# A change to a kernel

A Trainium2 kernel in Tile for eight cores. Each change is traced through the code before it is run; then its result is given, and at the end why.

## The inputs

From the reference program:

~~~python
D_MODEL = 2048
BATCH = 1
SEQ = 256
DEPTH = 1
ATTN_WIDTH = D_MODEL // 2
CONV_WIDTH = D_MODEL - ATTN_WIDTH
D_MIX = ATTN_WIDTH + CONV_WIDTH
DIFF_HEAD_DIM = 64
N_DIFF_HEADS = ATTN_WIDTH // (2 * DIFF_HEAD_DIM)
CONV_KERNEL = 31
Q_BLOCK = 128
PEER_HEADS = 8
PEER_KEYS = 128
N_EXPERTS = PEER_KEYS * PEER_KEYS
PEER_TOPK = 16
PEER_KEY_DIM = 256
PEER_TOK_BLOCK = 64
EPS = 1e-6
IN_COLS = 3 * ATTN_WIDTH + 2 * CONV_WIDTH
kernel_name = "hybrid_diffattn_conformer_peer_block"
_drawn_inputs = setup_float32
def setup_float32(seed: int = 0) -> dict:
    key = jax.random.key(0)
    ks = jax.random.split(key, 24)
    D = D_MODEL
    f32 = jnp.float32
    nrm = lambda k, shape, s: jax.random.normal(k, shape, f32) * s
    gain = lambda k, shape: 1.0 + nrm(k, shape, 0.05)
    return {
        "x": nrm(ks[0], (BATCH, SEQ, D), 1.0),
        "c": nrm(ks[1], (BATCH, D), 1.0),
        "w_ada": nrm(ks[2], (DEPTH, D, 6 * D), 0.2 * D ** -0.5),
        "b_ada": nrm(ks[3], (DEPTH, 6 * D), 0.01),
        "g_pre_mix": gain(ks[4], (DEPTH, D)),
        "g_post_mix": gain(ks[5], (DEPTH, D)),
        "g_pre_ffn": gain(ks[6], (DEPTH, D)),
        "g_post_ffn": gain(ks[7], (DEPTH, D)),
        "w_in": nrm(ks[8], (DEPTH, D, IN_COLS), D ** -0.5),
        "lambda_q1": nrm(ks[9], (DEPTH, DIFF_HEAD_DIM), 0.1),
        "lambda_k1": nrm(ks[10], (DEPTH, DIFF_HEAD_DIM), 0.1),
        "lambda_q2": nrm(ks[11], (DEPTH, DIFF_HEAD_DIM), 0.1),
        "lambda_k2": nrm(ks[12], (DEPTH, DIFF_HEAD_DIM), 0.1),
        "g_subln": gain(ks[13], (DEPTH, 2 * DIFF_HEAD_DIM)),
        "conv_w": nrm(ks[14], (DEPTH, CONV_KERNEL, CONV_WIDTH), CONV_KERNEL ** -0.5),
        "conv_b": nrm(ks[15], (DEPTH, CONV_WIDTH), 0.01),
        "conv_ln_g": gain(ks[16], (DEPTH, CONV_WIDTH)),
        "conv_ln_b": nrm(ks[17], (DEPTH, CONV_WIDTH), 0.01),
        "w_out": nrm(ks[18], (DEPTH, D_MIX, D), D_MIX ** -0.5),
        "peer_wq": nrm(ks[19], (DEPTH, D, PEER_HEADS * PEER_KEY_DIM), D ** -0.5),
        "peer_k1": nrm(ks[20], (DEPTH, PEER_KEYS, PEER_KEY_DIM // 2), (PEER_KEY_DIM // 2) ** -0.5),
        "peer_k2": nrm(ks[21], (DEPTH, PEER_KEYS, PEER_KEY_DIM // 2), (PEER_KEY_DIM // 2) ** -0.5),
        "peer_u": nrm(ks[22], (DEPTH, N_EXPERTS, D), D ** -0.5),
        "peer_v": nrm(ks[23], (DEPTH, N_EXPERTS, D), (PEER_HEADS * PEER_TOPK) ** -0.5),
    }
def setup_float32(seed=0):
    import zlib
    import numpy as np
    out = dict(_drawn_inputs(seed))
    spreads = {}
    factors = {'g_pre_mix': 3.672,
     'g_post_mix': 4.355,
     'g_post_ffn': 8.0,
     'lambda_q1': 8.0,
     'lambda_k1': 8.0,
     'lambda_k2': 31.777,
     'g_subln': 5.113,
     'conv_b': 8.0,
     'conv_ln_g': 5.733,
     'conv_ln_b': 8.0,
     'lambda_q2': 2.778}
    for name, (base, spread) in spreads.items():
        noise = np.random.default_rng([zlib.crc32(name.encode()), seed]).standard_normal(out[name].shape)
        drawn = base * np.exp(spread * noise) if base else spread * noise
        out[name] = __import__('jax').numpy.asarray(drawn.astype(out[name].dtype))
    for name, factor in factors.items():
        out[name] = (out[name] * factor).astype(out[name].dtype)
    return out
def setup_inputs():
    return {k: jnp.asarray(v).astype(jnp.bfloat16) for k, v in setup_float32(0).items()}
~~~

## The kernel

This version passes the check below.

~~~python
import contextlib
import numpy as np
from concourse import bass, mybir
F32 = mybir.dt.float32
BF = mybir.dt.bfloat16
U32 = mybir.dt.uint32
ACT = mybir.ActivationFunctionType
ALU = mybir.AluOpType
AX = mybir.AxisListType
GROUPS = [list(range(8))]
EPS = 1e-6
LAMBDA_INIT = 0.8 - 0.6 * 1.0
NT = 20
U_MID = 9
V_EARLY = 5
CORES = ("core_a", "core_b", "hbm")
TT = range(2)
def input_shard_spec():
    last2 = (None, CORES)
    return {
        "w_ada": (None, CORES, None),
        "c": last2,
        "g_post_mix": last2,
        "g_pre_ffn": last2,
        "g_post_ffn": last2,
        "conv_w": (None, None, CORES),
        "conv_b": last2,
        "conv_ln_g": last2,
        "conv_ln_b": last2,
        "w_out": (None, None, CORES),
        "peer_wq": (None, None, CORES),
        "peer_u": (None, CORES, None),
        "peer_v": (None, CORES, None),
    }
class Exchange:
    def __init__(self, tc, outs):
        self.ctx = tc.collective(replica_groups=GROUPS, shared_outs=outs, sems=len(outs))
        self.cc = self.ctx.__enter__()
        self.n = 0
    def send(self, out, in_, pattern, form="repeat"):
        sem = self.cc.sems[self.n]
        self.n += 1
        inc = self.cc.remote_dma_broadcast_einops(out, in_, remote_sem=sem, **{form: pattern})
        self.cc.wait_inc(sem, inc, acquire=[out])
    def close(self):
        self.ctx.__exit__(None, None, None)
def kernel(tc, ins, outs):
    nc = tc.nc
    v, s, g, pe, sp = nc.vector, nc.scalar, nc.gpsimd, nc.tensor, nc.sync
    dep = mybir.DependencyInfo(mybir.DependencyClass.Sync, mybir.DependencyReason.DATA)
    bulk = []
    def pace(ins_, depth=2, after=None):
        if len(bulk) >= depth:
            tc.add_manual_dep(ins_.ins, bulk[-depth].ins.name, dep, reason="pace")
        if after is not None:
            tc.add_manual_dep(ins_.ins, after.ins.name, dep, reason="keep the queue clear for an exchange")
        bulk.append(ins_)
    def bulk_load(out, in_, depth=2, after=None):
        pace(sp.dma_start(out=out, in_=in_), depth, after)
    with contextlib.ExitStack() as st:
        K = st.enter_context(tc.sbuf_pool(name="keep", bufs=1))
        W = st.enter_context(tc.sbuf_pool(name="work", bufs=1))
        PS = st.enter_context(tc.psum_pool(name="ps", bufs=2))
        st.enter_context(tc.manual_schedule())
        def u4(shape, dt, name):
            return K.tile(list(shape), dt, name=name, tag="u4", bufs=16)
        def v4(shape, dt, name):
            return K.tile(list(shape), dt, name=name, tag="v4", bufs=9)
        def o4(shape, dt, name):
            return K.tile(list(shape), dt, name=name, tag="o4", bufs=4)
        def w1(name, shape=(128, 256), dt=F32):
            return W.tile(list(shape), dt, name=name, tag="w1", bufs=10)
        def w2(name, shape=(128, 2, 256), dt=F32):
            return W.tile(list(shape), dt, name=name, tag="w2", bufs=5)
        def small(name, n=2, dt=F32):
            return K.tile([128, n], dt, name=name)
        def psum(tag, shape=(128, 512), dt=F32):
            return PS.tile(list(shape), dt, name=tag, bufs={"tr": 2, "mm": 4, "gg": 2}[tag])
        ident_f = K.tile([128, 128], F32, name="ident_f")
        g.memset(ident_f[:], 0.0)
        g.affine_select(out=ident_f[:], in_=ident_f[:], pattern=[[-1, 128]], compare_op=ALU.not_equal,
                        fill=1.0, base=0, channel_multiplier=1)
        rel = K.tile([128, 384], F32, name="rel")
        ks = [slice(0, 128), slice(128, 384)]
        for tt in TT:
            n = 128 * (tt + 1)
            g.iota(rel[:, ks[tt]], pattern=[[1, n]], base=-128 * tt, channel_multiplier=-1,
                   allow_small_or_imprecise_dtypes=True)
            g.affine_select(out=rel[:, ks[tt]], in_=rel[:, ks[tt]], pattern=[[-1, n]], compare_op=ALU.is_ge,
                            fill=-1e30, base=128 * tt, channel_multiplier=1)
        iota16 = small("iota16", 16)
        g.iota(iota16[:], pattern=[[1, 16]], base=0, channel_multiplier=0, allow_small_or_imprecise_dtypes=True)
        iota128 = o4([128, 128, 16], BF, "iota128")
        g.iota(iota128[:], pattern=[[1, 128], [0, 16]], base=0, channel_multiplier=0,
               allow_small_or_imprecise_dtypes=True)
        tokrel = small("tokrel", 16)
        g.iota(tokrel[:], pattern=[[1, 16]], base=0, channel_multiplier=-1, allow_small_or_imprecise_dtypes=True)
        m1g = K.tile([128, 8, 32], F32, name="m1g")
        ex = Exchange(tc, [m1g[:]])
        rowsC = K.tile([2, 128], BF, name="rowsC")
        s.dma_start(out=rowsC[:], in_=ins["c"].rearrange("o (r q) -> (o r) q", q=128))
        rowsA = K.tile([128, 128], BF, name="rowsA")
        rowsB = K.tile([128, 128], BF, name="rowsB")
        v.memset(rowsA[:], 0.0)
        v.memset(rowsB[:], 0.0)
        r128 = lambda ap: ap.rearrange("o (r q) -> (o r) q", q=128)
        ada_v = ins["w_ada"][0].rearrange("(k p) n -> p k n", p=128)
        def ada_load(i, start, tile=v4):
            pair = []
            for k in range(2):
                a = tile([128, 2048], BF, "ada")
                start(out=a[:], in_=ada_v[:, k, 2048 * i : 2048 * (i + 1)])
                pair.append(a)
            return pair
        adaA = [ada_load(i, sp.dma_start) for i in range(2)]
        s.dma_start(out=rowsA[0:32, :], in_=r128(ins["b_ada"][:, 0:4096]))
        s.dma_start(out=rowsA[32:48, :], in_=r128(ins["g_pre_mix"][:, :]))
        x_nat = [u4([128, 2048], BF, "x_nat") for _ in TT]
        for tt in TT:
            sp.dma_start(out=x_nat[tt][:], in_=ins["x"][0, 128 * tt : 128 * tt + 128, :])
        pid = sp.partition_id()
        gpid = g.partition_id()
        g.dma_start(out=rowsB[0:31, :], in_=ins["conv_w"][0])
        g.dma_start(out=rowsB[31:32, :], in_=ins["conv_b"][:, :])
        g.dma_start(out=rowsB[32:33, :], in_=ins["conv_ln_g"][:, :])
        g.dma_start(out=rowsB[33:34, :], in_=ins["conv_ln_b"][:, :])
        g.dma_start(out=rowsB[34:35, :], in_=ins["g_subln"][:, :])
        g.dma_start(out=rowsB[35:37, :], in_=r128(ins["g_post_mix"][:, :]))
        g.dma_start(out=rowsB[37:39, :], in_=r128(ins["g_pre_ffn"][:, :]))
        ident_b = K.tile([128, 128], BF, name="ident_b")
        v.tensor_copy(ident_b[:], ident_f[:])
        ones_f = K.tile([128, 128], F32, name="ones_f")
        v.memset(ones_f[:], 1.0)
        brow = K.tile([1, 4], F32, name="brow")
        v.memset(brow[:], 0.0)
        upad = W.tile([128, 286], F32, name="upad")
        v.memset(upad[:, 0:30], 0.0)
        uhl = W.tile([128, 2, 288], BF, name="uhl")
        v.memset(uhl[:, :, 0:30], 0.0)
        def rsqrt(out, in_, scale, tmp):
            v.tensor_scalar(tmp, in_, scale, EPS, ALU.mult, ALU.add)
            s.activation(tmp, tmp, ACT.Sqrt)
            v.reciprocal(out, tmp)
        def rsqrt_newton(e, out, in_, scale, tmp, eps=EPS):
            yield e.tensor_scalar(in_, in_, scale, eps, ALU.mult, ALU.add)
            yield v.tensor_scalar(out.bitcast(U32), in_.bitcast(U32), 1, None, ALU.logical_shift_right)
            yield v.tensor_scalar(out.bitcast(U32), out.bitcast(U32), -1.0, float(0x5F1FFFF9), ALU.mult, ALU.add)
            for a, b in ((-0.703952253, 1.681913), (-0.5, 1.5)):
                yield e.tensor_tensor(tmp, out, out, ALU.mult)
                yield e.scalar_tensor_tensor(tmp, tmp, a, in_, ALU.mult, ALU.mult)
                yield e.scalar_tensor_tensor(out, tmp, b, out, ALU.add, ALU.mult)
        def bcast(cols, ps):
            for i, c_ in enumerate(cols):
                pe.matmul(ps[:, 128 * i : 128 * i + 128], c_.to_broadcast([128, 128]), ident_f[:], start=True, stop=True)
            return ps
        tp = psum("tr", (128, 2), BF)
        pe.transpose(tp[:], rowsC[:], ident_b[0:2, 0:2])
        cT = small("cT")
        v.tensor_copy(cT[:], tp[:])
        sig = small("sig")
        s.activation(sig[:], cT[:], ACT.Tanh, scale=0.5)
        v.tensor_scalar(sig[:], sig[:], 0.5, 0.5, ALU.mult, ALU.add)
        cs = small("cs")
        v.tensor_tensor(cs[:], sig[:], cT[:], ALU.mult)
        chl = K.tile([128, 2, 2], BF, name="chl")
        v.tensor_copy(chl[:, :, 0], cs[:])
        v.tensor_tensor(chl[:, :, 1], cs[:], chl[:, :, 0], ALU.subtract)
        def ada_mm(ps, cb0, a):
            for cb in range(16):
                for k in range(2):
                    pe.matmul(ps[:, cb0 + cb, :], a[k][:, 128 * cb : 128 * cb + 128], chl[:, k, :],
                              start=(k == 0), stop=(k == 1))
        mp1 = psum("mm", (128, 32, 2))
        ada_mm(mp1, 0, adaA[0])
        tp = psum("tr", (128, 128), BF)
        pe.transpose(tp[:], rowsA[:], ident_b[:])
        vecA = K.tile([128, 64], F32, name="vecA")
        v.tensor_copy(vecA[:], tp[:, 0:64])
        ada_mm(mp1, 16, adaA[1])
        m1p = small("m1p", 32)
        m1r = v.tensor_reduce(m1p[:], mp1[:], AX.X, ALU.add)
        ex.send(m1g[:], m1p[:], "R p f -> S p R f")
        ex.close()
        win = {}
        win_v = ins["w_in"][0].rearrange("(k p) n -> p k n", p=128)
        for j in (4, 3, 0, 1, 2):
            win[j] = v4([128, 16, 128], BF, "win")
            for k in range(0, 16, 8):
                bulk_load(win[j][:, k : k + 8], win_v[:, k : k + 8, bass.ds(pid * 128 + 1024 * j, 128)], after=m1r)
        g.dma_start(out=rowsB[39:41, :], in_=r128(ins["g_post_ffn"][:, :]))
        g.dma_start(
            out=rowsB[41:49, :],
            in_=ins["b_ada"][0, 4096:12288].rearrange("(q n) -> q n", q=4)[:, bass.ds(gpid * 256, 256)]
            .rearrange("q (r n) -> q r n", n=128),
        )
        lamv = K.tile([1, 4, 64], BF, name="lamv")
        for i, n in enumerate(("lambda_q1", "lambda_k1", "lambda_q2", "lambda_k2")):
            g.dma_start(out=lamv[:, i, :], in_=ins[n][:, :])
        tab = nc.inline_tensor(
            np.array([[2.0 ** -(i + 1), 16.0 * i] for i in range(8)], np.float32), name="core_tab"
        )
        g.dma_start(out=brow[:, 1:3], in_=tab[bass.ds(gpid, 1), :])
        ssx = small("ssx")
        def x_square(tt):
            junk = K.tile([128, 2048], BF, name="junk", tag="h2")
            s.activation(junk[:], x_nat[tt][:], ACT.Square, accum_out=ssx[:, tt : tt + 1])
        x_square(0)
        xT = [u4([128, 8, 256], BF, "xT") for _ in range(2)]
        def x_transpose(tt, q, copy):
            tp = psum("tr", (128, 8, 128), BF)
            for i in range(8):
                pe.transpose(tp[:, i, :], x_nat[tt][:, 128 * (8 * q + i) : 128 * (8 * q + i + 1)], ident_b[:])
            copy(xT[q][:, :, 128 * tt : 128 * tt + 128], tp[:])
        x_transpose(0, 0, v.tensor_copy)
        x_transpose(0, 1, s.copy)
        mod1 = small("mod1", 32)
        v.tensor_reduce(mod1[:], m1g[:].rearrange("p r f -> p f r"), AX.X, ALU.add)
        v.tensor_tensor(mod1[:], mod1[:], vecA[:, 0:32], ALU.add)
        gs = small("gs", 16)
        v.scalar_tensor_tensor(gs[:], mod1[:, 16:32], 1.0, vecA[:, 32:48], ALU.add, ALU.mult)
        x_transpose(1, 0, v.tensor_copy)
        hh = K.tile([128, 16, 2, 258], BF, name="hh", tag="b16")
        v.tensor_copy(hh[:, :, 0, 256], mod1[:, 0:16])
        v.tensor_tensor(hh[:, :, 0, 257], mod1[:, 0:16], hh[:, :, 0, 256], ALU.subtract)
        xd = lambda d: xT[d // 8][:, d % 8, :]
        for d in range(16):
            if d == 1:
                x_transpose(1, 1, v.tensor_copy)
            hi, lo, gd = hh[:, d, 0, 0:256], hh[:, d, 1, 0:256], gs[:, d : d + 1]
            if d in (7, 14):
                xg = w1("xg")
                g.tensor_scalar(xg[:], xd(d), gd, None, ALU.mult)
                g.tensor_copy(hi, xg[:])
                g.tensor_tensor(lo, xg[:], hi, ALU.subtract)
            else:
                s.activation(hi, xd(d), ACT.Copy, scale=gd)
                v.scalar_tensor_tensor(lo, xd(d), gd, hi, ALU.mult, ALU.subtract)
        x_square(1)
        rx, rtmp = small("rx"), small("rtmp")
        x_own = K.tile([128, 2, 256], BF, name="x_own")
        sp.dma_start(
            out=x_own[:],
            in_=ins["x"][0].rearrange("(a p) d -> p a d", p=128)[:, :, bass.ds(pid * 256, 256)],
        )
        k12 = K.tile([128, 2, 128], BF, name="k12")
        sp.dma_start(out=k12[:, 0, :], in_=ins["peer_k1"][0])
        sp.dma_start(out=k12[:, 1, :], in_=ins["peer_k2"][0])
        UT, V = {}, {}
        uv, vvw = ins["peer_u"][0], ins["peer_v"][0]
        def u_load(b):
            UT[b] = u4([128, 16, 128], BF, "ut")
            pace(sp.dma_start_transpose(out=UT[b][:], in_=uv[128 * b : 128 * b + 128, :]))
        def v_load(b, **kw):
            V[b] = (u4 if (5 <= b < 11 or b == 15) else v4)([128, 2048], BF, "V")
            bulk_load(V[b][:], vvw[128 * b : 128 * b + 128, :], **kw)
        def w256(name, tile=v4, after=(None, None)):
            out = []
            for i in range(2):
                w_ = tile([128, 8, 256], BF, name)
                bulk_load(w_[:], ins[name][0, 1024 * i : 1024 * i + 1024, :].rearrange("(k p) n -> p k n", p=128),
                          after=after[i])
                out.append(w_)
            return out
        wout = w256("w_out")
        ada2 = [ada_load(i, bulk_load) for i in (2, 3)]
        def proj_t(j, ps=None, ds=range(16)):
            ps = ps or psum("mm", (128, 258))
            for d in ds:
                pe.matmul(ps[:], win[j][:, d, :], hh[:, d, 0, :], start=(d == 0), stop=False, skip_group_check=True)
                pe.matmul(ps[:, 0:256], win[j][:, d, :], hh[:, d, 1, 0:256], start=False, stop=(d == 15), skip_group_check=True)
            return ps
        def evac(ps, name):
            b_ = W.tile([128, 1], F32, name="pb", bufs=5)
            v.tensor_reduce(b_[:], ps[:, 256:258], AX.X, ALU.add)
            t_ = w1(name)
            v.tensor_tensor(t_[:], ps[:, 0:256], rb[:], ALU.mult)
            return t_, b_
        gate_ps = proj_t(4, ds=range(11))
        tp = psum("tr", (128, 128), BF)
        pe.transpose(tp[:], rowsB[:], ident_b[:])
        vec = K.tile([128, 64], F32, name="vec")
        v.tensor_copy(vec[:], tp[:, 0:64])
        proj_t(4, gate_ps, range(11, 16))
        dg = u4([128, 16, 128], BF, "dg"), u4([128, 16, 128], BF, "dg")
        def diag(j, e):
            out, c_ = dg[j // 16][:, j % 16, :], vec[:, j : j + 1]
            if e is s:
                s.activation(out, ident_b[:], ACT.Copy, scale=c_)
            else:
                v.tensor_scalar(out, ident_b[:], c_, None, ALU.mult)
        newton = rsqrt_newton(v, rx[:], ssx[:], 1.0 / 2048, rtmp[:])
        ssq = small("ssq")
        v.tensor_copy(ssq[:], ssx[:])
        for j in range(NT - 6):
            next(newton, None)
            diag(j, v)
        for j in range(NT - 6, NT):
            diag(j, s)
        lp = K.tile([1, 2, 64], F32, name="lp")
        v.tensor_tensor(lp[:], lamv[:, 0:4:2, :], lamv[:, 1:4:2, :], ALU.mult)
        ls = K.tile([1, 2], F32, name="ls")
        v.tensor_reduce(ls[:], lp[:], AX.X, ALU.add)
        a_ps = proj_t(3, ds=range(10))
        rbp = bcast([rx[:, 0:1], rx[:, 1:2]], psum("gg", (128, 256)))
        proj_t(3, a_ps, range(10, 16))
        rb = K.tile([128, 256], F32, name="rb")
        s.copy(rb[:], rbp[:])
        gt_, gb_ = evac(gate_ps, "gt_")
        gbh = small("gbh", 1)
        v.tensor_scalar(gbh[:], gb_[:], 0.5, None, ALU.mult)
        s.activation(gt_[:], gt_[:], ACT.Tanh, scale=0.5, bias=gbh[:])
        s.activation(ls[:], ls[:], ACT.Exp)
        v.tensor_scalar(gt_[:], gt_[:], 0.5, 0.5, ALU.mult, ALU.add)
        at_, ab_ = evac(a_ps, "at_")
        v.scalar_tensor_tensor(upad[:, 30:286], at_[:], ab_[:], gt_[:], ALU.add, ALU.mult)
        v.tensor_copy(uhl[:, 0, 30:286], upad[:, 30:286])
        v.tensor_tensor(uhl[:, 1, 30:286], upad[:, 30:286], uhl[:, 0, 30:286], ALU.subtract)
        v.tensor_scalar(brow[:, 0:1], ls[:, 0:1], ls[:, 1:2], LAMBDA_INIT, ALU.subtract, ALU.add)
        q_ps = proj_t(0)
        ps = psum("tr", (128, 4))
        pe.matmul(ps[:], ones_f[0:1, :], brow[:], start=True, stop=True)
        cps = psum("gg", (128, 256))
        for j in range(NT):
            for hl in range(2):
                pe.matmul(cps[:], dg[j // 16][:, j % 16, :], uhl[:, hl, j : j + 256], start=(j + hl == 0), stop=(j + hl == NT))
        acc = [[w1("acc"), w1("acc")] for _ in range(2)]
        last = [None, None]
        for n, j in enumerate(range(NT, 31)):
            c_ = n % 2
            if n < 2:
                v.tensor_scalar(acc[c_][0][:], upad[:, j : j + 256], vec[:, j : j + 1], vec[:, 31:32] if n == 0 else None,
                                ALU.mult, ALU.add if n == 0 else ALU.bypass)
                last[c_] = acc[c_][0]
            else:
                nxt = acc[c_][(n // 2) % 2]
                v.scalar_tensor_tensor(nxt[:], upad[:, j : j + 256], vec[:, j : j + 1], last[c_][:], ALU.mult, ALU.add)
                last[c_] = nxt
        core = small("core", 4)
        v.tensor_copy(core[:], ps[:])
        neg_lam = small("neg_lam", 1)
        v.tensor_scalar(neg_lam[:], core[:, 0:1], -1.0, None, ALU.mult)
        gsub = small("gsub", 1)
        v.tensor_scalar(gsub[:], vec[:, 34:35], 1.0 - LAMBDA_INIT, None, ALU.mult)
        v.tensor_scalar(rel[:], rel[:], core[:, 1:2], None, ALU.mult)
        v.tensor_tensor(last[0][:], last[0][:], last[1][:], ALU.add)
        qt_, qb_ = evac(q_ps, "qt_")
        qT = qt_
        s.activation(qT[:], qt_[:], ACT.Identity, bias=qb_[:])
        k_ps = proj_t(1, ds=range(5))
        yc = w2("yc")
        v.tensor_tensor(yc[:, 0, :], cps[:], last[0][:], ALU.add)
        s.activation(yc[:, 1, :], yc[:, 0, :], ACT.Square)
        ps = psum("gg", (128, 4))
        for tt in TT:
            for i in range(2):
                pe.matmul(ps[:, 2 * tt + i : 2 * tt + i + 1], yc[:, i, 128 * tt : 128 * tt + 128], ones_f[:, 0:1], start=True, stop=True)
        cst = small("cst", 4)
        cst_i = v.tensor_copy(cst[:], ps[:])
        proj_t(1, k_ps, range(5, 16))
        csg = K.tile([128, 8, 4], F32, name="csg")
        yg = {}
        for src in (1, 0):
            for hl in range(2):
                yg[src, hl] = u4([128, 8, 256], BF, "yg")
        m2g = K.tile([128, 8, 8], F32, name="m2g")
        xsg = K.tile([128, 8, 6], F32, name="xsg")
        h2 = K.tile([128, 2, 2, 8, 256], BF, name="h2", tag="h2")
        ex = Exchange(tc, [csg[:], yg[1, 0][:], yg[1, 1][:], m2g[:], yg[0, 0][:], yg[0, 1][:], xsg[:]] + [h2[:, hl, j] for hl in TT for j in TT])
        ex.send(csg[:], cst[:], "R p f -> S p R f")
        ada2.append(ada_load(4, lambda out, in_: bulk_load(out, in_, after=cst_i)))
        ada2.append(ada_load(5, bulk_load, u4))
        ct = K.tile([128, 2, 2], F32, name="ct")
        v.tensor_reduce(ct[:].rearrange("p a b -> p (a b)"), csg[:].rearrange("p r f -> p f r"), AX.X, ALU.add)
        mean = small("mean")
        v.tensor_scalar(mean[:], ct[:, :, 0], 1.0 / 1024, None, ALU.mult)
        var = small("var")
        v.tensor_tensor(var[:], mean[:], mean[:], ALU.mult)
        v.scalar_tensor_tensor(var[:], ct[:, :, 1], 1.0 / 1024, var[:], ALU.mult, ALU.subtract)
        crs = small("crs")
        newton = rsqrt_newton(v, crs[:], var[:], 1.0, rtmp[:])
        for _ in range(3):
            next(newton)
        kt_, kb_ = evac(k_ps, "kt_")
        kT = kt_
        s.activation(kT[:], kt_[:], ACT.Identity, bias=kb_[:])
        for _ in newton:
            pass
        nmr = small("nmr")
        v.scalar_tensor_tensor(nmr[:], mean[:], -1.0, crs[:], ALU.mult, ALU.mult)
        sps = [psum("gg", (128, 384)), psum("mm", (128, 384))]
        v_ps = proj_t(2, ds=range(5))
        for m in range(2):
            for tt in TT:
                pe.matmul(sps[m][:, ks[tt]], qT[64 * m : 64 * m + 64, 128 * tt : 128 * tt + 128],
                          kT[64 * m : 64 * m + 64, 0 : 128 * (tt + 1)], start=True, stop=True)
        b12 = psum("mm", (128, 2, 256))
        bcast([crs[:, 0:1], crs[:, 1:2]], b12[:, 0, :])
        bcast([nmr[:, 0:1], nmr[:, 1:2]], b12[:, 1, :])
        proj_t(2, v_ps, range(5, 16))
        sc = [w2("sc", (128, 384)) for _ in range(2)]
        mx, z_ = K.tile([128, 2, 2], F32, name="mx"), K.tile([128, 2, 2], F32, name="z_")
        for m in range(2):
            v.scalar_tensor_tensor(sc[m][:], sps[m][:], 0.125, rel[:], ALU.mult, ALU.add)
            for tt in TT:
                v.tensor_reduce(mx[:, tt, m : m + 1], sc[m][:, ks[tt]], AX.X, ALU.max, negate=True)
            for tt in TT:
                s.activation(sc[m][:, ks[tt]], sc[m][:, ks[tt]], ACT.Exp, bias=mx[:, tt, m : m + 1], accum_out=z_[:, tt, m : m + 1])
        yn, ys = w1("yn"), w1("ys")
        v.tensor_tensor(yn[:], yc[:, 0, :], b12[:, 0, :], ALU.mult)
        v.tensor_tensor(yn[:], yn[:], b12[:, 1, :], ALU.add)
        v.tensor_scalar(yn[:], yn[:], vec[:, 32:33], vec[:, 33:34], ALU.mult, ALU.add)
        s.activation(ys[:], yn[:], ACT.Tanh, scale=0.5)
        dummy = K.tile([1, 1], F32, name="dummy")
        s.activation(dummy[:], ones_f[0:1, 0:1], ACT.Sqrt)
        w_, zz = small("w_"), small("zz")
        v.reciprocal(w_[:], z_[:, :, 1])
        v.tensor_scalar(w_[:], w_[:], neg_lam[:], None, ALU.mult)
        v.tensor_tensor(w_[:], w_[:], z_[:, :, 0], ALU.mult)
        for tt in TT:
            v.scalar_tensor_tensor(sc[0][:, ks[tt]], sc[1][:, ks[tt]], w_[:, tt : tt + 1], sc[0][:, ks[tt]], ALU.mult, ALU.add)
        vt_, vb_ = evac(v_ps, "vt_")
        v.tensor_scalar(ys[:], ys[:], 0.5, 0.5, ALU.mult, ALU.add)
        v.tensor_tensor(ys[:], ys[:], yn[:], ALU.mult)
        yhl = {k: K.tile([128, 256], BF, name=f"yhl{k[0]}{k[1]}") for k in yg}
        def send_y(src, y):
            v.tensor_copy(yhl[src, 0][:], y)
            ex.send(yg[src, 0][:], yhl[src, 0][:], "R p t -> S p R t")
            lo = v.tensor_tensor(yhl[src, 1][:], y, yhl[src, 0][:], ALU.subtract)
            ex.send(yg[src, 1][:], yhl[src, 1][:], "R p t -> S p R t")
            return lo
        y1_i = send_y(1, ys[:])
        v.tensor_tensor(zz[:], z_[:, :, 0], z_[:, :, 0], ALU.mult)
        v.tensor_scalar(zz[:], zz[:], EPS, None, ALU.mult)
        mp2 = psum("mm", (128, 64, 2))
        ada_mm(mp2, 0, ada2[0])
        tp = psum("tr", (128, 3, 128))
        for i in range(3):
            pe.transpose(tp[:, i, :], sc[0][:, 128 * i : 128 * i + 128], ident_f[:])
        aT = W.tile([128, 3, 128], F32, name="aT")
        s.copy(aT[:], tp[:])
        s.activation(vt_[:], vt_[:], ACT.Identity, bias=vb_[:])
        ada_mm(mp2, 16, ada2[1])
        tp = psum("tr", (128, 2, 128))
        for tt in TT:
            pe.transpose(tp[:, tt, :], vt_[:, 128 * tt : 128 * tt + 128], ident_f[:])
        vv = w1("vv", (128, 2, 128))
        s.copy(vv[:], tp[:])
        op = psum("gg", (128, 2, 128))
        for tt in TT:
            for kb in range(tt + 1):
                pe.matmul(op[:, tt, :], aT[:, tt + kb, :], vv[:, kb, :], start=(kb == 0), stop=(kb == tt))
        ada_mm(mp2, 32, ada2[2])
        ada_mm(mp2, 48, ada2[3])
        wq = w256("peer_wq", u4, after=(None, y1_i))
        so, ro, to = small("so"), small("ro"), small("to")
        jo = w1("jo", (128, 2, 128))
        for tt in TT:
            s.activation(jo[:, tt, :], op[:, tt, :], ACT.Square, accum_out=so[:, tt : tt + 1])
        v.scalar_tensor_tensor(to[:], so[:], 1.0 / 128, zz[:], ALU.mult, ALU.add)
        s.activation(to[:], to[:], ACT.Sqrt)
        v.reciprocal(ro[:], to[:])
        on = w1("on", (128, 2, 128))
        tp = psum("tr", (128, 2, 128))
        for tt in TT:
            v.tensor_scalar(on[:, tt, :], op[:, tt, :], ro[:, tt : tt + 1], None, ALU.mult)
            pe.transpose(tp[:, tt, :], on[:, tt, :], ident_f[:])
        ya = w1("ya")
        v.tensor_scalar(ya[:], tp[:].rearrange("p a b -> p (a b)"), gsub[:], None, ALU.mult)
        def m2_cols(out, ps, q):
            v.tensor_reduce(out, ps[:, 16 * q : 16 * q + 16, :].rearrange("p (s j) h -> p s j h", j=2), AX.X, ALU.add)
        y0_i = send_y(0, ya[:])
        for b in range(3):
            v_load(b, after=y0_i)
        m2p = K.tile([128, 8, 8], F32, name="m2p")
        for q in range(4):
            m2_cols(m2p[:, :, 2 * q : 2 * q + 2], mp2, q)
        ex.n, n_m2 = 3, ex.n
        ex.send(m2g[:], m2p[:], "R p S f -> S p R f", "rearrange")
        ex.n = 6
        tp = psum("tr", (128, 2, 128), BF)
        pe.transpose(tp[:, 0, :], k12[:, 0, :], ident_b[:])
        pe.transpose(tp[:, 1, :], k12[:, 1, :], ident_b[:])
        keyT = K.tile([128, 2, 128], F32, name="keyT")
        s.copy(keyT[:], tp[:])
        mo = K.tile([128, 4, 2], F32, name="mo")
        v.tensor_reduce(mo[:].rearrange("p a b -> p (a b)"), m2g[:].rearrange("p r f -> p f r"), AX.X, ALU.add)
        v.tensor_tensor(mo[:].rearrange("p a b -> p (a b)"), mo[:].rearrange("p a b -> p (a b)"), vec[:, 41:49], ALU.add)
        cm = small("cm")
        v.tensor_tensor(cm[:], mo[:, 0, :], vec[:, 35:37], ALU.mult)
        gs2 = small("gs2")
        v.scalar_tensor_tensor(gs2[:], mo[:, 2, :], 1.0, vec[:, 37:39], ALU.add, ALU.mult)
        mx_ps = [psum("mm", (128, 256)) for _ in TT]
        def out_mm(src, hl, tt):
            for r in range(8):
                pe.matmul(mx_ps[tt][:], yg[src, hl][:, r, 128 * tt : 128 * tt + 128], wout[src][:, r, :],
                          start=(src == 1 and r + hl == 0), stop=(src == 0 and r + hl == 8))
        for hl in range(2):
            for tt in TT:
                out_mm(1, hl, tt)
        cmp_ = bcast([cm[:, 0:1], cm[:, 1:2]], psum("gg", (128, 256)))
        cmb = K.tile([128, 256], F32, name="cmb")
        s.copy(cmb[:], cmp_[:])
        for tt in TT:
            for hl in range(2):
                out_mm(0, hl, tt)
        mt = w2("mt")
        xst = K.tile([128, 2, 3], F32, name="xst")
        for tt in TT:
            v.tensor_tensor(mt[:, tt, :], mx_ps[tt][:], cmb[:], ALU.mult)
            j1, j2, j3 = w1("j1"), w1("j2"), w1("j3")
            s.activation(j1[:], mx_ps[tt][:], ACT.Square, accum_out=xst[:, tt, 0:1])
            v.scalar_tensor_tensor(j2[:], mt[:, tt, :], 1.0, x_own[:, tt, :], ALU.mult, ALU.mult, accum_out=xst[:, tt, 1:2])
            st_i = s.activation(j3[:], mt[:, tt, :], ACT.Square, accum_out=xst[:, tt, 2:3])
        for b in range(3, V_EARLY):
            v_load(b, after=st_i)
        ex.send(xsg[:], xst[:].rearrange("p a b -> p (a b)"), "R p f -> S p R f")
        xs = K.tile([128, 2, 3], F32, name="xs")
        v.tensor_reduce(xs[:].rearrange("p a b -> p (a b)"), xsg[:].rearrange("p r f -> p f r"), AX.X, ALU.add)
        rm, r1 = small("rm"), small("r1")
        s0, b0 = small("s0"), K.tile([128, 2, 2], F32, name="b0")
        rsqrt(rm[:], xs[:, :, 0], 1.0 / 2048, rtmp[:])
        v.tensor_scalar(b0[:, :, 0], xs[:, :, 1], 2.0 / 2048, None, ALU.mult)
        v.tensor_scalar(b0[:, :, 1], xs[:, :, 2], 1.0 / 2048, None, ALU.mult)
        v.tensor_scalar(s0[:], ssq[:], 1.0 / 2048, EPS, ALU.mult, ALU.add)
        x1, h2n = w2("x1"), w2("h2n")
        for tt in TT:
            v.tensor_scalar(rtmp[:, tt : tt + 1], b0[:, tt, 1:2], rm[:, tt : tt + 1], b0[:, tt, 0:1], ALU.mult, ALU.add)
        for tt in TT:
            v.tensor_scalar(rtmp[:, tt : tt + 1], rtmp[:, tt : tt + 1], rm[:, tt : tt + 1], s0[:, tt : tt + 1], ALU.mult, ALU.add)
        s.activation(rtmp[:], rtmp[:], ACT.Sqrt)
        v.scalar_tensor_tensor(x1[:, 0, :], mt[:, 0, :], rm[:, 0:1], x_own[:, 0, :], ALU.mult, ALU.add)
        v.reciprocal(r1[:], rtmp[:])
        v.scalar_tensor_tensor(x1[:, 1, :], mt[:, 1, :], rm[:, 1:2], x_own[:, 1, :], ALU.mult, ALU.add)
        s.activation(h2n[:, 0, :], x1[:, 0, :], ACT.Copy, scale=r1[:, 0:1])
        v.tensor_scalar(h2n[:, 1, :], x1[:, 1, :], r1[:, 1:2], None, ALU.mult)
        hps = [psum("gg", (128, 256)) for _ in range(2)]
        for tt in TT:
            for j in range(2):
                pe.transpose(hps[j][:, 128 * tt : 128 * tt + 128], h2n[:, tt, 128 * j : 128 * j + 128], ident_f[:])
        h2o = [K.tile([128, 2, 256], BF, name=f"h2o{hl}") for hl in range(2)]
        h32 = w2("h32")
        s.activation(h2o[0][:, 0, :], hps[0][:], ACT.Identity, scale=gs2[:, 0:1], bias=mo[:, 1, 0:1])
        h2_i = v.tensor_scalar(h2o[0][:, 1, :], hps[1][:], gs2[:, 1:2], mo[:, 1, 1:2], ALU.mult, ALU.add)
        for j in TT:
            ex.send(h2[:, 0, j], h2o[0][:, j, :], "R p t -> S p R t")
        for j in TT:
            v.tensor_scalar(h32[:, j, :], hps[j][:], gs2[:, j : j + 1], mo[:, 1, j : j + 1], ALU.mult, ALU.add)
            v.tensor_tensor(h2o[1][:, j, :], h32[:, j, :], h2o[0][:, j, :], ALU.subtract)
            ex.send(h2[:, 1, j], h2o[1][:, j, :], "R p t -> S p R t")
        ex.close()
        s.activation(dummy[:], ones_f[0:1, 0:1], ACT.Gelu)
        x1n = K.tile([128, 2, 256], BF, name="x1n")
        s.copy(x1n[:], x1[:])
        for b in range(U_MID):
            u_load(b)
        qp = [psum("mm", (128, 256)) for _ in range(2)]
        for n in range(12):
            pe.matmul(qp[n % 2][:], ident_b[:], wout[0][:, n % 8, :], start=True, stop=True)
        for hl in range(2):
            for j in range(2):
                for r in range(8):
                    d = 2 * r + j
                    for i in range(2):
                        pe.matmul(qp[i][:], wq[d // 8][:, d % 8, 128 * i : 128 * i + 128], h2[:, hl, j, r, :],
                                  start=(hl + j + r == 0), stop=(hl + j + r == 9))
        qh = [w1("qh") for _ in range(2)]
        s.copy(qh[0][:], qp[0][:])
        v.tensor_copy(qh[1][:], qp[1][:])
        ga = K.tile([128, 2, 16, 256], BF, name="ga", tag="b16")
        ge, act = ga[:, 0], ga[:, 1]
        def u_matmul(b):
            ps = psum("mm", (128, 256))
            for d in range(16):
                pe.matmul(ps[:], UT[b][:, d, :], h2[:, 0, d % 2, d // 2, :], start=(d == 0), stop=(d == 15))
            s.activation(ge[:, b, :], ps[:], ACT.Gelu)
        def top16(jobs):
            for vals, idx, src, tmp in jobs:
                v.max(vals[:, 0:8], src)
            for vals, idx, src, tmp in jobs:
                v.match_replace(tmp, vals[:, 0:8], src, -1e30)
            for vals, idx, src, tmp in jobs:
                v.max(vals[:, 8:16], tmp)
            for vals, idx, src, tmp in jobs:
                v.max_index(idx[:, 0:8], vals[:, 0:8], src)
            for vals, idx, src, tmp in jobs:
                v.max_index(idx[:, 8:16], vals[:, 8:16], tmp)
        tv = K.tile([128, 2, 3, 16], F32, name="tv")
        ti = K.tile([128, 2, 3, 16], U32, name="ti")
        jobs = []
        for tt in TT:
            ps = psum("gg", (128, 2, 128))
            ss = w1("ss", (128, 2, 128))
            for i in range(2):
                pe.matmul(ps[:, i, :], qh[i][:, 128 * tt : 128 * tt + 128], keyT[:, i, :], start=True, stop=True)
                jobs.append((tv[:, tt, i, :], ti[:, tt, i, :], ps[:, i, :], ss[:, i, :]))
        top16(jobs)
        for b in range(4):
            u_matmul(b)
        cand = w2("cand")
        candt = w2("candt")
        for tt in TT:
            v.tensor_tensor(cand[:, tt, :].rearrange("p (a b) -> p a b", a=16),
                            tv[:, tt, 0, :].unsqueeze(2).to_broadcast([128, 16, 16]),
                            tv[:, tt, 1, :].unsqueeze(1).to_broadcast([128, 16, 16]), ALU.add)
        top16([(tv[:, tt, 2, :], ti[:, tt, 2, :], cand[:, tt, :], candt[:, tt, :]) for tt in TT])
        et = K.tile([128, 2, 16], F32, name="et")
        en = K.tile([128, 2, 16], F32, name="en")
        ez = small("ez")
        v.tensor_tensor(et[:], tv[:, :, 2, :], tv[:, :, 2, 0:1].to_broadcast([128, 2, 16]), ALU.subtract)
        s.activation(et[:], et[:], ACT.Tanh, scale=0.5)
        pi = K.tile([128, 2, 2, 16], U32, name="pi")
        pf = K.tile([128, 2, 2, 16], F32, name="pf")
        tf = K.tile([128, 2, 2, 16], F32, name="tf")
        v.tensor_scalar(pi[:, :, 0, :], ti[:, :, 2, :], 4, None, ALU.logical_shift_right)
        v.tensor_scalar(pi[:, :, 1, :], ti[:, :, 2, :], 15, None, ALU.bitwise_and)
        v.tensor_copy(tf[:], ti[:, :, 0:2, :])
        v.tensor_copy(pf[:], pi[:])
        eqa = [w2("eqa", (128, 2, 16, 16)) for _ in TT]
        for tt in TT:
            v.tensor_tensor(eqa[tt][:].rearrange("p i k j -> p (i k) j"),
                            pf[:, tt].rearrange("p i k -> p (i k)").unsqueeze(2).to_broadcast([128, 32, 16]),
                            iota16[:].unsqueeze(1).to_broadcast([128, 32, 16]), ALU.is_equal)
        rt = K.tile([128, 2, 3, 16], BF, name="rt")
        for tt in TT:
            v.tensor_tensor(eqa[tt][:], eqa[tt][:], tf[:, tt].unsqueeze(2).to_broadcast([128, 2, 16, 16]), ALU.mult)
        v.tensor_scalar(en[:], et[:], -1.0, 1.0, ALU.mult, ALU.add)
        v.reciprocal(en[:], en[:])
        v.scalar_tensor_tensor(et[:], et[:], 1.0, en[:], ALU.add, ALU.mult)
        v.tensor_reduce(ez[:], et[:], AX.X, ALU.add)
        with nc.allow_low_precision(reason="sum of one small integer and zeros"):
            for tt in TT:
                v.tensor_reduce(rt[:, tt, 0:2, :], eqa[tt][:], AX.X, ALU.add)
        v.reciprocal(ez[:], ez[:])
        v.tensor_tensor(rt[:, :, 2, :], et[:], ez[:].unsqueeze(2).to_broadcast([128, 2, 16]), ALU.mult)
        rta = K.tile([128, 8, 2, 3, 16], BF, name="rta")
        ex = Exchange(tc, [rta[:]])
        ex.send(rta[:], rt[:], "R p a f k -> S p R a f k")
        ex.close()
        for b in range(U_MID, 16):
            u_load(b)
        for b in range(4, 7):
            u_matmul(b)
        selp = small("selp", 16)
        v.tensor_scalar(selp[:], tokrel[:], core[:, 2:3], None, ALU.add)
        sel = small("sel", 16, BF)
        v.tensor_scalar(sel[:], selp[:], 0.0, None, ALU.is_equal)
        rtb = K.tile([128, 2, 3, 8, 16], BF, name="rtb")
        for tt in TT:
            v.tensor_copy(rtb[:, tt], rta[:, :, tt].rearrange("p h f k -> p f h k"))
        slp = psum("gg", (128, 2, 3, 16))
        for tt in TT:
            for f in range(3):
                pe.matmul(slp[:, tt, f, :], rtb[:, tt, f].rearrange("p h k -> p (h k)"), sel[:], start=True, stop=True)
        sl = K.tile([128, 2, 3, 16], BF, name="sl")
        v.tensor_copy(sl[:], slp[:])
        gr = [K.tile([128, 8, 16, 16], BF, name=f"gr{tt}") for tt in TT]
        ex = Exchange(tc, [t_[:] for t_ in gr])
        for tt in TT:
            bc = lambda f: sl[:, tt, f, :].unsqueeze(1).to_broadcast([128, 128, 16])
            o2 = o4([128, 128, 16], BF, "o2")
            v.tensor_tensor(o2[:], iota128[:], bc(1), ALU.is_equal)
            o1 = o4([128, 128, 16], BF, "o1")
            v.tensor_tensor(o1[:], iota128[:], bc(0), ALU.is_equal)
            v.tensor_tensor(o1[:], o1[:], bc(2), ALU.mult)
            for b in (7, 8) if tt == 0 else (9, 10):
                u_matmul(b)
            gsn = o4([128, 8, 16, 16], BF, "gsn")
            for c4 in range(4):
                gp = psum("gg", (128, 4, 128))
                for t in range(4):
                    pe.matmul(gp[:, t, :], o2[:, :, 4 * c4 + t], o1[:, :, 4 * c4 + t], start=True, stop=True)
                dst = gsn[:, :, :, 4 * c4 : 4 * c4 + 4].rearrange("p c b t -> p t (c b)")
                if c4 % 2:
                    s.copy(dst, gp[:])
                else:
                    v.tensor_copy(dst, gp[:])
            ex.send(gr[tt][:].rearrange("p c b t -> p c (b t)"), gsn[:].rearrange("p c b t -> p c (b t)"),
                    "R p S f -> S p R f", "rearrange")
        ex.close()
        for b in range(V_EARLY, 16):
            v_load(b)
        for b in range(11, 14):
            u_matmul(b)
        for b in range(14, 16):
            u_matmul(b)
        s.activation(dummy[:], ones_f[0:1, 0:1], ACT.Sqrt)
        x1a = [u4([128, 8, 256], BF, "x1a") for _ in TT]
        ffr = [u4([128, 8, 256], BF, "ffr") for _ in TT]
        fia2 = K.tile([128, 2, 8, 129], F32, name="fia2", tag="h2")
        ex = Exchange(tc, [x1a[0][:], x1a[1][:], ffr[0][:], fia2[:, 0], ffr[1][:], fia2[:, 1]])
        for tt in TT:
            ex.send(x1a[tt][:], x1n[:, tt, :], "R p d -> S p R d")
        def gate_act(tt, b0, n):
            bs, ts = slice(b0, b0 + n), slice(128 * tt, 128 * tt + 128)
            v.tensor_tensor(act[:, bs, ts].rearrange("p b (r t) -> p b r t", r=8),
                            ge[:, bs, ts].rearrange("p b (r t) -> p b r t", r=8),
                            gr[tt][:, :, bs, :].rearrange("p r b t -> p b r t"), ALU.mult)
        ffp = [u4([128, 8, 256], BF, "ffp") for _ in TT]
        def v_out(tt, dc, ps):
            for i, copy in enumerate((s.copy, v.tensor_copy)):
                copy(ffp[tt][:, 2 * dc + i, :], ps[:, 256 * i : 256 * i + 256])
        def v_mm(tt, dc, b, ps):
            pe.matmul(ps[:], act[:, b, 128 * tt : 128 * tt + 128], V[b][:, 512 * dc : 512 * dc + 512], start=(b == 0), stop=(b == 15))
        for tt in TT:
            for h in range(4):
                gate_act(tt, 4 * h, 4)
        ps0 = [psum("mm", (128, 512)) for _ in range(4)]
        for b in range(16):
            for dc in range(4):
                v_mm(0, dc, b, ps0[dc])
        for dc in range(4):
            v_out(0, dc, ps0[dc])
        ex.send(ffr[0][:], ffp[0][:], "R p S f -> S p R f", "rearrange")
        cf = small("cf")
        v.tensor_tensor(cf[:], mo[:, 3, :], vec[:, 39:41], ALU.mult)
        def v_dc(tt, dc, tag):
            ps = psum(tag, (128, 512))
            for b in range(16):
                v_mm(tt, dc, b, ps)
            v_out(tt, dc, ps)
        def reduce_ff(tt):
            fp = psum("tr", (128, 256))
            for r in range(8):
                pe.matmul(fp[:], ident_b[:], ffr[tt][:, r, :], start=(r == 0), stop=(r == 7))
            fin = K.tile([128, 129], F32, name=f"fin{tt}")
            jf = w1("jf")
            s.activation(jf[:], fp[:], ACT.Square, accum_out=fin[:, 128:129])
            v.tensor_tensor(fin[:, 0:128].bitcast(BF), fp[:], cfb[:], ALU.mult)
            ex.send(fia2[:, tt], fin[:], "R p f -> S p R f")
        def finish(tt):
            fia = fia2[:, tt]
            sf, rf = small(f"sf{tt}", 1), small(f"rf{tt}", 1)
            v.tensor_reduce(sf[:], fia[:, :, 128:129].rearrange("p r o -> p (r o)"), AX.X, ALU.add)
            rsqrt(rf[:], sf[:], 1.0 / 2048, rtmp[:, tt : tt + 1])
            oo = u4([128, 8, 256], BF, "oo")
            for h in range(2):
                hs = slice(4 * h, 4 * h + 4)
                f = fia[:, hs, 0:128].bitcast(BF)
                if h == 0:
                    v.scalar_tensor_tensor(oo[:, hs], f, rf[:], x1a[tt][:, hs], ALU.mult, ALU.add)
                    fs = w2("fs", (128, 4, 256), BF)
                    s.activation(fs[:], fia[:, 4:8, 0:128].bitcast(BF), ACT.Copy, scale=rf[:])
                else:
                    v.tensor_tensor(oo[:, hs], fs[:], x1a[tt][:, hs], ALU.add)
                sp.dma_start(out=outs[0][0, 128 * tt : 128 * tt + 128, 1024 * h : 1024 * h + 1024],
                             in_=oo[:, hs].rearrange("p a b -> p (a b)"))
        v_dc(1, 0, "gg")
        cfp = bcast([cf[:, 0:1], cf[:, 1:2]], psum("tr", (128, 256)))
        cfb = K.tile([128, 256], F32, name="cfb")
        s.copy(cfb[:], cfp[:])
        v_dc(1, 1, "gg")
        reduce_ff(0)
        v_dc(1, 2, "mm")
        finish(0)
        v_dc(1, 3, "mm")
        ex.send(ffr[1][:], ffp[1][:], "R p S f -> S p R f", "rearrange")
        reduce_ff(1)
        finish(1)
        ex.close()
~~~

## The check

Each version is built for the chip and then run in the instruction-level simulator with its race detector on. The run must end, and the outputs must be finite and agree with the reference within bounds. A version can fail by a data race, a semaphore race, a deadlock, NaN or inf, wrong values, a read of memory that it has not written, or a refusal by the build. The simulator fills memory that was never written with NaN and refuses most reads of bytes that still belong to an earlier tile. Tile gives a tile its slot at its first write; tiles of one tag take their slots in the order in which the code first writes them, while other ready work may be reordered; a deadlock over slots is found when the kernel is built.

## Change 1, to the kernel above

~~~diff
--- before.py
+++ after.py
@@ -11,7 +11,8 @@
 EPS = 1e-6
 LAMBDA_INIT = 0.8 - 0.6 * 1.0
 NT = 20
-U_MID = 9
+U_EARLY = 2
+U_MID = 10
 V_EARLY = 5
 CORES = ("core_a", "core_b", "hbm")
 TT = range(2)
@@ -262,7 +263,9 @@
                 out.append(w_)
             return out
         wout = w256("w_out")
-        ada2 = [ada_load(i, bulk_load) for i in (2, 3)]
+        for b in range(U_EARLY):
+            u_load(b)
+        ada2 = [ada_load(2, bulk_load)]
         def proj_t(j, ps=None, ds=range(16)):
             ps = ps or psum("mm", (128, 258))
             for d in ds:
@@ -367,7 +370,8 @@
         h2 = K.tile([128, 2, 2, 8, 256], BF, name="h2", tag="h2")
         ex = Exchange(tc, [csg[:], yg[1, 0][:], yg[1, 1][:], m2g[:], yg[0, 0][:], yg[0, 1][:], xsg[:]] + [h2[:, hl, j] for hl in TT for j in TT])
         ex.send(csg[:], cst[:], "R p f -> S p R f")
-        ada2.append(ada_load(4, lambda out, in_: bulk_load(out, in_, after=cst_i)))
+        ada2.append(ada_load(3, lambda out, in_: bulk_load(out, in_, after=cst_i)))
+        ada2.append(ada_load(4, bulk_load))
         ada2.append(ada_load(5, bulk_load, u4))
         ct = K.tile([128, 2, 2], F32, name="ct")
         v.tensor_reduce(ct[:].rearrange("p a b -> p (a b)"), csg[:].rearrange("p r f -> p f r"), AX.X, ALU.add)
@@ -445,13 +449,18 @@
             pe.transpose(tp[:, tt, :], vt_[:, 128 * tt : 128 * tt + 128], ident_f[:])
         vv = w1("vv", (128, 2, 128))
         s.copy(vv[:], tp[:])
+        ada_mm(mp2, 32, ada2[2])
         op = psum("gg", (128, 2, 128))
         for tt in TT:
             for kb in range(tt + 1):
                 pe.matmul(op[:, tt, :], aT[:, tt + kb, :], vv[:, kb, :], start=(kb == 0), stop=(kb == tt))
-        ada_mm(mp2, 32, ada2[2])
-        ada_mm(mp2, 48, ada2[3])
-        wq = w256("peer_wq", u4, after=(None, y1_i))
+        wq = w256("peer_wq", u4, after=(y1_i, y1_i))
+        mx_ps = [psum("mm", (128, 256)) for _ in TT]
+        def out_mm(src, hl, tt):
+            for r in range(8):
+                pe.matmul(mx_ps[tt][:], yg[src, hl][:, r, 128 * tt : 128 * tt + 128], wout[src][:, r, :],
+                          start=(src == 1 and r + hl == 0), stop=(src == 0 and r + hl == 8))
+        out_mm(1, 0, 0)
         so, ro, to = small("so"), small("ro"), small("to")
         jo = w1("jo", (128, 2, 128))
         for tt in TT:
@@ -471,38 +480,33 @@
         y0_i = send_y(0, ya[:])
         for b in range(3):
             v_load(b, after=y0_i)
+        ada_mm(mp2, 48, ada2[3])
         m2p = K.tile([128, 8, 8], F32, name="m2p")
         for q in range(4):
             m2_cols(m2p[:, :, 2 * q : 2 * q + 2], mp2, q)
         ex.n, n_m2 = 3, ex.n
         ex.send(m2g[:], m2p[:], "R p S f -> S p R f", "rearrange")
         ex.n = 6
-        tp = psum("tr", (128, 2, 128), BF)
-        pe.transpose(tp[:, 0, :], k12[:, 0, :], ident_b[:])
-        pe.transpose(tp[:, 1, :], k12[:, 1, :], ident_b[:])
-        keyT = K.tile([128, 2, 128], F32, name="keyT")
-        s.copy(keyT[:], tp[:])
         mo = K.tile([128, 4, 2], F32, name="mo")
         v.tensor_reduce(mo[:].rearrange("p a b -> p (a b)"), m2g[:].rearrange("p r f -> p f r"), AX.X, ALU.add)
         v.tensor_tensor(mo[:].rearrange("p a b -> p (a b)"), mo[:].rearrange("p a b -> p (a b)"), vec[:, 41:49], ALU.add)
         cm = small("cm")
         v.tensor_tensor(cm[:], mo[:, 0, :], vec[:, 35:37], ALU.mult)
+        cf = small("cf")
+        v.tensor_tensor(cf[:], mo[:, 3, :], vec[:, 39:41], ALU.mult)
         gs2 = small("gs2")
         v.scalar_tensor_tensor(gs2[:], mo[:, 2, :], 1.0, vec[:, 37:39], ALU.add, ALU.mult)
-        mx_ps = [psum("mm", (128, 256)) for _ in TT]
-        def out_mm(src, hl, tt):
-            for r in range(8):
-                pe.matmul(mx_ps[tt][:], yg[src, hl][:, r, 128 * tt : 128 * tt + 128], wout[src][:, r, :],
-                          start=(src == 1 and r + hl == 0), stop=(src == 0 and r + hl == 8))
-        for hl in range(2):
-            for tt in TT:
-                out_mm(1, hl, tt)
+        for hl, tt in ((0, 1), (1, 0), (1, 1)):
+            out_mm(1, hl, tt)
+        out_mm(0, 0, 0)
         cmp_ = bcast([cm[:, 0:1], cm[:, 1:2]], psum("gg", (128, 256)))
         cmb = K.tile([128, 256], F32, name="cmb")
         s.copy(cmb[:], cmp_[:])
-        for tt in TT:
-            for hl in range(2):
-                out_mm(0, hl, tt)
+        cfp = bcast([cf[:, 0:1], cf[:, 1:2]], psum("tr", (128, 256)))
+        cfb = K.tile([128, 256], F32, name="cfb")
+        s.copy(cfb[:], cfp[:])
+        for hl, tt in ((1, 0), (0, 1), (1, 1)):
+            out_mm(0, hl, tt)
         mt = w2("mt")
         xst = K.tile([128, 2, 3], F32, name="xst")
         for tt in TT:
@@ -518,10 +522,12 @@
         v.tensor_reduce(xs[:].rearrange("p a b -> p (a b)"), xsg[:].rearrange("p r f -> p f r"), AX.X, ALU.add)
         rm, r1 = small("rm"), small("r1")
         s0, b0 = small("s0"), K.tile([128, 2, 2], F32, name="b0")
-        rsqrt(rm[:], xs[:, :, 0], 1.0 / 2048, rtmp[:])
+        v.tensor_scalar(rtmp[:], xs[:, :, 0], 1.0 / 2048, EPS, ALU.mult, ALU.add)
+        s.activation(rtmp[:], rtmp[:], ACT.Sqrt)
         v.tensor_scalar(b0[:, :, 0], xs[:, :, 1], 2.0 / 2048, None, ALU.mult)
         v.tensor_scalar(b0[:, :, 1], xs[:, :, 2], 1.0 / 2048, None, ALU.mult)
         v.tensor_scalar(s0[:], ssq[:], 1.0 / 2048, EPS, ALU.mult, ALU.add)
+        v.reciprocal(rm[:], rtmp[:])
         x1, h2n = w2("x1"), w2("h2n")
         for tt in TT:
             v.tensor_scalar(rtmp[:, tt : tt + 1], b0[:, tt, 1:2], rm[:, tt : tt + 1], b0[:, tt, 0:1], ALU.mult, ALU.add)
@@ -551,8 +557,13 @@
         s.activation(dummy[:], ones_f[0:1, 0:1], ACT.Gelu)
         x1n = K.tile([128, 2, 256], BF, name="x1n")
         s.copy(x1n[:], x1[:])
-        for b in range(U_MID):
+        for b in range(U_EARLY, U_MID):
             u_load(b)
+        tp = psum("tr", (128, 2, 128), BF)
+        pe.transpose(tp[:, 0, :], k12[:, 0, :], ident_b[:])
+        pe.transpose(tp[:, 1, :], k12[:, 1, :], ident_b[:])
+        keyT = K.tile([128, 2, 128], F32, name="keyT")
+        s.copy(keyT[:], tp[:])
         qp = [psum("mm", (128, 256)) for _ in range(2)]
         for n in range(12):
             pe.matmul(qp[n % 2][:], ident_b[:], wout[0][:, n % 8, :], start=True, stop=True)
@@ -638,7 +649,7 @@
         ex.close()
         for b in range(U_MID, 16):
             u_load(b)
-        for b in range(4, 7):
+        for b in range(4, 9):
             u_matmul(b)
         selp = small("selp", 16)
         v.tensor_scalar(selp[:], tokrel[:], core[:, 2:3], None, ALU.add)
@@ -662,10 +673,13 @@
             o1 = o4([128, 128, 16], BF, "o1")
             v.tensor_tensor(o1[:], iota128[:], bc(0), ALU.is_equal)
             v.tensor_tensor(o1[:], o1[:], bc(2), ALU.mult)
-            for b in (7, 8) if tt == 0 else (9, 10):
-                u_matmul(b)
+            if tt == 0:
+                u_matmul(9)
+            u_matmul(10 + 2 * tt)
             gsn = o4([128, 8, 16, 16], BF, "gsn")
             for c4 in range(4):
+                if c4 == 2:
+                    u_matmul(11 + 2 * tt)
                 gp = psum("gg", (128, 4, 128))
                 for t in range(4):
                     pe.matmul(gp[:, t, :], o2[:, :, 4 * c4 + t], o1[:, :, 4 * c4 + t], start=True, stop=True)
@@ -679,8 +693,6 @@
         ex.close()
         for b in range(V_EARLY, 16):
             v_load(b)
-        for b in range(11, 14):
-            u_matmul(b)
         for b in range(14, 16):
             u_matmul(b)
         s.activation(dummy[:], ones_f[0:1, 0:1], ACT.Sqrt)
@@ -711,8 +723,6 @@
         for dc in range(4):
             v_out(0, dc, ps0[dc])
         ex.send(ffr[0][:], ffp[0][:], "R p S f -> S p R f", "rearrange")
-        cf = small("cf")
-        v.tensor_tensor(cf[:], mo[:, 3, :], vec[:, 39:41], ALU.mult)
         def v_dc(tt, dc, tag):
             ps = psum(tag, (128, 512))
             for b in range(16):
@@ -745,9 +755,6 @@
                 sp.dma_start(out=outs[0][0, 128 * tt : 128 * tt + 128, 1024 * h : 1024 * h + 1024],
                              in_=oo[:, hs].rearrange("p a b -> p (a b)"))
         v_dc(1, 0, "gg")
-        cfp = bcast([cf[:, 0:1], cf[:, 1:2]], psum("tr", (128, 256)))
-        cfb = K.tile([128, 256], F32, name="cfb")
-        s.copy(cfb[:], cfp[:])
         v_dc(1, 1, "gg")
         reduce_ff(0)
         v_dc(1, 2, "mm")
~~~

### Trace

1. Hunks in order.
- Constants: `U_EARLY = 2`, `U_MID = 10`.
- `u_load(0)` and `u_load(1)` move up behind `w_out` (u4 tag, SP queue). `ada2` starts with pair 2 only.
- Pairs 3 and 4 load after the csg send (v4); pair 5 stays in u4.
- `ada_mm(mp2, 32, ...)` moves before `op`. Both wq loads wait on `y1_i`. `mx_ps`/`out_mm` are defined earlier, and `out_mm(1, 0, 0)` is issued early (mm tag).
- `ada_mm(mp2, 48, ...)` goes after `send_y(0)`. The `keyT` block leaves. `cf`, `cfp` and `cfb` arrive (tr tag). The remaining `out_mm` calls are reordered.
- `rsqrt(rm...)` is opened up, with the reciprocal later.
- The second u_load range is 2..9, and `keyT` lands before `qp`.
- u_matmuls become 4..8, then 9, 10, 11 and 12, 13 inside the tt loop. The old 11..13 loop and the old cf/cfp/cfb code go.

2. u4 slots (16), in first-write order: x_nat 2, xT 2, ut0 and ut1 2, dg 2 make 8. yg 4 makes 12, pair 5 makes 14, wq 2 makes 16. Even with no release counted, all fit, whether yg takes slots at the Exchange or at its sends. ut2..ut9 then need 8. By then x_nat, xT, dg and pair 5 (8 slots) have had their last readers in earlier code: the last is `ada_mm(mp2, 48, ada2[3])`, before the m2 send. The four yg slots are also free after `out_mm`. Enough.

3. ut10..ut15 need 6 more while ut0..ut9 hold 10: 16 exactly. The six are yg's four and wq's two; wq's last read is in the `qp` loop, before the rta exchange. No release depends on a later instruction on the SP queue. V5..V10 and V15 then need 7, met by ut0..ut6, whose `u_matmul` calls precede `v_load`. Next come x1a 2, ffr 2, ffp 2 and oo 2: 7 + 8 = 15. No slot cycle in u4.

4. v4 slots (9): adaA 4, win 5. wout takes the first two adaA slots and pair 2 the other two. Pair 3 takes those of win[4] and win[3], pair 4 those of win[0] and win[1]. `proj_t(1, k_ps, range(5, 16))` stands before the csg send, so win[1] is released by earlier code. V0..V2 take win[2] and pair 2; V3 and V4 take pair 3, read by `ada_mm(mp2, 16, ada2[1])`. V11..V14 find wout and pair 4 free. The `ada2` indices still hold column blocks 2, 3, 4, 5 in order.

5. Can the early transposing DMA meet another core's traffic? The Trainium skill (DMA page) warns that DMA transposes in flight with remote writes can hang a core. Both early loads stand after the first `ex.close()` and before the csg `Exchange`; the later ones likewise stand between a close and the next Exchange. Tile also serializes transposes against remote sends. The remaining question is whether waiting for them closes a cycle: u_load(0) waits by `bulk[-depth]` on wout[0]'s load, which needs the win loads, which need `m1r`. None needs csg, so a send waiting for ut1 proceeds. Arrivals from a faster core are governed by lines not printed. All transposes are on SP, so there is one stream.

6. wq: `after=(y1_i, y1_i)`. `y1_i` is a DVE subtract that runs before and depends on neither wq nor anything behind it on SP. The pace dependencies point only backwards.

7. Early `out_mm(1, 0, 0)`: it reads yg[1,0], whose send and `wait_inc(..., acquire=[out])` are in `send_y(1)`, already issued. PE now waits there for every core's high half before the `on` transposes. Does any core's y1 send need y0 from another? Of this Exchange's arrivals `ys` needs csg only, so each core reaches its send and the wait ends.

8. Accumulation in mx_ps. tt 0: (1,0) early, then (1,1), (0,0), (0,1). tt 1: (1,0), (1,1), (0,0), (0,1). `start` is true only for src 1, hl 0, r 0, and `stop` only for src 0, hl 1, r 7. Each chain has one start, at its head. Would a start elsewhere clear its bits? The Trainium skill (PSUM page) makes the zero region one bank. mm has four banks and two live tiles never share one: mp2, mx_ps[0] and mx_ps[1] are separate, and sps[1], v_ps and b12 were read out before. Chains broken by other work therefore keep their sums.

9. mp2: each column runs k=0 start, then k=1 at once, so a later start cannot spoil a finished column. All four `ada_mm` calls precede `m2_cols`, which reads columns 0..63. DVE reads that bank only after PE's last write to it, under Tile's dependency. No column is missed.

10. Semaphores: `ex.n, n_m2 = 3, ex.n` gives m2g `sems[3]`, which the y0 high half also took (sends 0; 1, 2; 3, 4). Does the change newly expose the shared semaphore? y0's sends still precede the m2 send in code. The m2 send becomes later, because `ada_mm(mp2, 48, ...)` now follows y0's transposes on PE, and `m2p` needs it. How the wait counts shared increments is in unseen lines; no printed ordering between the two is removed. This stays a residual risk, not a finding.

11. cf: `mo[:, 3, :]` is written just above, and `vec[:, 39:41]` comes from rowsB rows 39..40, loaded before the rowsB transpose. cfp is 1 KiB in a tr bank, copied by ScalarE to cfb before `reduce_ff(0)` reads it. rowsB and vec are not rewritten. The names close cleanly.

12. keyT: k12 was loaded early; the two BF transposes go to one tr tile, then `s.copy`, all before the `jobs` loop reads keyT. Its old place left no wait that another block relied on; tr has two banks and earlier tr tiles have readers before this point.

13. The opened rsqrt: rtmp gets scale and EPS, then Sqrt, then `v.reciprocal(rm[:], rtmp[:])` before the loop overwrites `rtmp[:, tt : tt + 1]`. The three DVE lines between write b0 and s0 only. Same values.

14. u_matmul coverage: 0..3; 4..8; 9, 10 and 11 (tt 0); 12 and 13 (tt 1); 14, 15. Each once. u_matmul(9) reads UT[9], loaded in range(2, 10); 10..13 read loads issued after the rta close. At c4 = 2 the u_matmul uses an mm bank while gp cycles the two gg banks, with readers in code order. o4 and gsn are untouched, and `gate_act` follows them all.

15. Operands: no new tile shape, no matmul width is changed, and no GpSimd operand in PSUM is added. SBUF does not grow.

16. Weighing: no certain fault found. The riskiest new access is the early read of yg[1,0] into mx_ps[0], closed by `wait_inc(sem, inc, acquire=[out])` and by the mm bank of its own. Next are the early transposes beside the csg exchange, closed by their place before the Exchange opens. The forecast is a pass, with the shared `sems[3]` as the remaining doubt.

Verdict before the run: it passes the check (chance of passing: 80 in 100).

### Result

The version failed with a semaphore race.

~~~text
concourse.bass_interp.WorkerRaceCondition: Worker process crashed during simulation: 1 (exit code 1), 3 (exit code 1), 4 (exit code 1), 7 (exit code 1)
Worker 1 raised bass_rust.SemaphoreRace: PE (I-3411) waits for semaphore $105 collective_4_88 >= 16, which can be met by core 0 (I-948) (incremented it to 2), core 0 (I-996) (incremented it to 4), core 6 (I-948) (incremented it to 6), core 2 (I-948) (incremented it to 8), core 3 (I-948) (incremented it to 10), core 6 (I-996) (incremented it to 12), core 7 (I-948) (incremented it to 14), core 2 (I-996) (incremented it to 16) and also by core 3 (I-948) (incremented it to 10), core 6 (I-996) (incremented it to 12), core 7 (I-948) (incremented it to 14), core 2 (I-996) (incremented it to 16), core [cut]
(The other workers' errors are in this exception's `raised`, and on stderr.)
~~~

## Trying a fix

Two instructions per sender, I-948 and I-996, each add 2 to $105, and PE I-3411 waits for 16; the list is cut. The csg send takes `sems[0]`, `send_y(1)` 1 and 2, `send_y(0)` 3 and 4. Then `ex.n, n_m2 = 3, ex.n` puts m2 on `sems[3]` with `yg[0, 0]`. Eight y0 increments make 16, but so do mixtures with m2, so unlanded data can be read. Before the change, `cmp_` needed cm and thus m2g, the full 32, before PE read `yg[0, 0]`. The change's `out_mm(0, 0, 0)` before `cmp_` removed that order, which step 10 missed. Giving each send its own semaphore ends such mixtures. Index 5 is free and is the natural counter value; moving the matmul back would keep the sharing. No other printed send repeats an index.

~~~diff
--- before.py
+++ after.py
@@ -485,7 +485,5 @@
         for q in range(4):
             m2_cols(m2p[:, :, 2 * q : 2 * q + 2], mp2, q)
-        ex.n, n_m2 = 3, ex.n
         ex.send(m2g[:], m2p[:], "R p S f -> S p R f", "rearrange")
-        ex.n = 6
         mo = K.tile([128, 4, 2], F32, name="mo")
         v.tensor_reduce(mo[:].rearrange("p a b -> p (a b)"), m2g[:].rearrange("p r f -> p f r"), AX.X, ALU.add)
~~~

The m2 send now takes `sems[5]` and leaves `ex.n` at 6, so xsg keeps 6 and the h2 sends 7 to 10: eleven sends on eleven semaphores. PE's 16 on `sems[3]` can come only from `yg[0, 0]`, and DVE waits for m2g's own 16. No tile, slot or DMA is added. The remaining risk is a fault elsewhere in the change that this race hid, such as around the early transposes; it weighs little. Chance of passing: 87 in 100.

The patched version passed the check.

The pass confirms that giving m2g its own semaphore ends the race. It does not test the early transposes or any other hunk alone, and the patched version was not run on a chip. The patch cures the fault and gives up no overlap and no part of the change.

## Why change 1 failed

A wait for at least a count identifies a buffer's data only if no increment of another send can fill it. Another send's increment that the wait did not count is safe only when the waiting engine already has the wait for it, or when it is ordered after the wait or after the increments that it counted. The passing kernel shared the counter too. There the `cmp_` bcast, through cm, brought PE the wait for the full count before any `out_mm(0, ...)`.

On a chip this would do harm (not run): the first set in the message lacks I-948 of cores 1, 4 and 5, so PE could multiply slices that have not arrived. The Trainium skill's DMA page warns of one semaphore shared by two DMAs in flight.

The trace in hindsight. Step 10 went wrong. It found that y0's high half and m2g share `sems[3]`, then closed with "no printed ordering between the two is removed" and left the rest to unseen wait counting. It looked only at the code order of the sends, which does not keep the counts apart. Eight senders on one counter have no common order.

The place to look was the reader. Step 1 recorded only that "The remaining `out_mm` calls are reordered", and step 8 used the new order for accumulation alone. The hunk prints `out_mm(0, 0, 0)` directly above `cmp_ = bcast([cm[:, 0:1], cm[:, 1:2]], ...)`. Following cm back through mo to m2g would have shown which wait the bcast carried.

Step 16 called the same semaphore a remaining doubt while forecasting a pass. It also ranked the early read of yg[1,0] as the riskiest new access, although no other send uses that buffer's semaphore; the early read of yg[0, 0] was the one that failed. The patched version keeps that early read and passes, so the matmul order needed no undoing.

To carry over. When a change moves a read of an exchanged buffer whose semaphore is used by two sends, find what earlier made that reader's engine wait for the second send's full count, and check that it still comes first. Without it, the read is safe only if each increment of the second send is ordered after the reader's wait or after the increments that this wait counts.
